# A change to a kernel

A Trainium2 kernel in Tile. Each change is traced through the code before it is run; then its result is given, and at the end why.

## The inputs

From the reference program:

~~~python
D_MODEL = 1024
BATCH = 1
SEQ = 512
DEPTH = 1
CHUNK = 64
HEAD_DIM = 64
H_SB = 8
H_CH = 8
W_SB = H_SB * HEAD_DIM
W_CH = H_CH * HEAD_DIM
MIX_WIDTH = W_SB + W_CH
LOOKBACK = 8
BAND = (LOOKBACK + 1) * CHUNK
REL_CLIP = 128
Q_BLOCK = 128
D_FF = 2816
PLE_DIM = 256
EPS = 1e-6
NEG_INF = -1e30
kernel_name = "hybrid_stickbreak_chunkattn_macaron_block"
_drawn_inputs = setup_inputs
def setup_inputs(seed: int = 0) -> dict:
    key = jax.random.key(seed)
    ks = jax.random.split(key, 24)
    f32 = jnp.float32
    def w(k, shape, fan_in):
        return jax.random.normal(k, shape, f32) * (fan_in ** -0.5)
    def gain(k, n):
        return 1.0 + 0.05 * jax.random.normal(k, (DEPTH, n), f32)
    return {
        "x": jax.random.normal(ks[0], (BATCH, SEQ, D_MODEL), f32),
        "p": jax.random.normal(ks[1], (DEPTH, BATCH, SEQ, PLE_DIM), f32),
        "g_ffn1_pre": gain(ks[2], D_MODEL),
        "g_ffn1_post": gain(ks[3], D_MODEL),
        "w_ffn1_gate": w(ks[4], (DEPTH, D_MODEL, D_FF), D_MODEL),
        "w_ffn1_up": w(ks[5], (DEPTH, D_MODEL, D_FF), D_MODEL),
        "w_ffn1_down": w(ks[6], (DEPTH, D_FF, D_MODEL), D_FF),
        "g_mix_pre": gain(ks[7], D_MODEL),
        "g_mix_post": gain(ks[8], D_MODEL),
        "w_in": w(ks[9], (DEPTH, D_MODEL, 3 * MIX_WIDTH), D_MODEL),
        "g_out_sb": gain(ks[10], W_SB),
        "g_out_ch": gain(ks[11], W_CH),
        "rel_bias": 0.02 * jax.random.normal(ks[12], (DEPTH, H_CH, 2 * REL_CLIP + 1), f32),
        "w_out": w(ks[13], (DEPTH, MIX_WIDTH, D_MODEL), MIX_WIDTH),
        "g_ffn2_pre": gain(ks[14], D_MODEL),
        "g_ffn2_post": gain(ks[15], D_MODEL),
        "w_ffn2_gate": w(ks[16], (DEPTH, D_MODEL, D_FF), D_MODEL),
        "w_ffn2_up": w(ks[17], (DEPTH, D_MODEL, D_FF), D_MODEL),
        "w_ffn2_down": w(ks[18], (DEPTH, D_FF, D_MODEL), D_FF),
        "w_ple_proj": w(ks[19], (DEPTH, PLE_DIM, D_MODEL), PLE_DIM),
        "w_ple_gate": w(ks[20], (DEPTH, D_MODEL, D_MODEL), D_MODEL),
        "g_ple_post": gain(ks[21], D_MODEL),
    }
def setup_inputs(seed=0):
    import zlib
    import numpy as np
    out = dict(_drawn_inputs(seed))
    spreads = {}
    factors = {'rel_bias': 8.0, 'g_ffn2_pre': 2.837, 'g_ffn2_post': 4.064, 'g_ple_post': 2.999}
    for name, (base, spread) in spreads.items():
        noise = np.random.default_rng([zlib.crc32(name.encode()), seed]).standard_normal(out[name].shape)
        drawn = base * np.exp(spread * noise) if base else spread * noise
        out[name] = __import__('jax').numpy.asarray(drawn.astype(out[name].dtype))
    for name, factor in factors.items():
        out[name] = (out[name] * factor).astype(out[name].dtype)
    return out
~~~

## The kernel

This version passes the check below. Parts that the changes do not touch are left out, as marked.

~~~python
from contextlib import ExitStack, contextmanager
import numpy as np
import concourse.bass as bass
import concourse.tile as tile
from concourse import mybir
from concourse._compat import with_exitstack
F32 = mybir.dt.float32
F32R = mybir.dt.float32r
I32 = mybir.dt.int32
AF = mybir.ActivationFunctionType
ALU = mybir.AluOpType
PSUM = bass.MemoryType.PSUM
P = 128
T = 512
HT = 256
D = 1024
KD = 8
DFF = 2816
KF = 22
EPS = 1e-6
LOOK = 3
RAW = 2
LAG_T = 3
LAG_AV = 5
START = 15
FILL = (2, 4, 3, 4, 3, 3, 2, 2, 4, 3, 2, 2, 3, 3, 2, 3, 4, 3, 2, 0, 4, 3, 2, 2, 2, 3, 4, 3, 4, 3, 3, 2, 3, 2, 1, 3, 3, 4, 4, 3, 2, 4, 2, 3, 3, 2, 4, 2, 3, 3, 1, 1, 1, 4, 3, 1, 3, 0, 0, 1, 0, 1, 1, 0, 1, 0, 0, 0, 0)
G_F1PRE, G_F1POST, G_MPRE, G_MPOST, G_F2PRE, G_F2POST, G_SB, G_CH = 0, 8, 16, 24, 32, 40, 48, 52
HALVES = ((0, HT), (HT, T))
PLAIN = 4
PAIRS = (KF - PLAIN) // 2
GROUPS = ((0, 8), (8, 16), (16, 22))
BUILD = 5
N1, Q1A, Q1B, NMA, NMB = (1, 16, 24), (9, 16), (8, 21), (34, 51), (68, 81)
QMA, QMB, N2A, N2B, Q2A, Q2B = (7, 13), (14, 21), (45, 73), (74, 77), (10, 17), (6, 11)
NO0, NO1 = (1, 6, 2), (7, 4)
DUP = True
ACT_SCALE = (0, 1)
B_AT, B_FIRST, NEXT_AT = 5, 0, (5, 7, 7, 7)
WARM = 10
TAIL_ROOT = 3
PLAN = (("v", 0, 0), ("v", 0, 1), ("qk", 2), ("qk", 3), ("v", 1, 0), ("qk", 4), ("qk", 5), ("qk", 6), ("v", 1, 1), ("qk", 7))
@with_exitstack
def block_kernel(ctx, tc, xT, pT, gains, ident_d, bias_d, wgu1, wst1, wd1, wqk, wv, wo, wgu2, wst2, wd2, wpp, wpg, gple, out):
    nc = tc.nc
    pe, act, dve, pool = nc.tensor, nc.scalar, nc.vector, nc.gpsimd
    cp = ctx.enter_context(tc.tile_pool(name="const", bufs=1))
    wp = ctx.enter_context(tc.tile_pool(name="wp", bufs=4))
    up = ctx.enter_context(tc.tile_pool(name="up", bufs=1))
    tp = ctx.enter_context(tc.tile_pool(name="tp", bufs=4))
    pp = ctx.enter_context(tc.tile_pool(name="pp", bufs=2, space=PSUM))
    ctx.enter_context(tc.manual_schedule(engines={mybir.EngineType.PE}))
    h = cp.tile([P, KD, T], F32, name="h")
    ident = cp.tile([P, P], F32, name="ident")
    ones = cp.tile([P, P], F32, name="ones")
    gt = cp.tile([P, 56], F32, name="gt")
    acc = cp.tile([P, T], F32, name="acc")
    Rpre = cp.tile([P, T], F32, name="Rpre")
    eps = cp.tile([P, 1], F32, name="eps")
    Rc, Rq, nRq = (cp.tile([P, 4], F32, name=q) for q in ("Rc", "Rq", "nRq"))
    def psum(tag, name, cols=T):
        return pp.tile([P, cols], F32, name=name, tag=tag, bufs=2)
    def tmp(name, tag):
        return tp.tile([P, T], F32, name=name, tag=f"t{tag}", bufs=1)
    def small(name):
        return tp.tile([P, 4], F32, name=name, tag=name.rstrip("01"), bufs=1)
    def gcol(base, k):
        return gt[:, base + k:base + k + 1]
    chunks = []
    def ffn_order():
        out = [("p", op, p) for op in (0, 1, 2, 4, 3, 6, 5) for p in range(2)]
        ends = {(k1 - PLAIN) // 2 - 1: g for g, (_, k1) in enumerate(GROUPS)}
        for p in range(2, PAIRS + 1):
            seq = [(0, p), (1, p), (6, p - 1), (2, p), (5, p - 1), (4, p), (3, p)]
            out += [("p", op, q) for op, q in seq if q < PAIRS and (q > 1 or p > 2)]
            if p < PAIRS and p - 1 in ends:
                out += [("d", ends[p - 1], m) for m in range(KD)]
        return out
    ffn_steps = ffn_order()
    def ffn_chunks(w_gu, w_st, w_d, first=0):
        chunks.extend((w_gu[c], 1024) for c in range(first, 4 + 2 * PLAIN - 4))
        for kind, a, b in ffn_steps:
            if kind == "p":
                chunks.append((w_st[b], (a, b)))
            else:
                chunks.append((w_d[a, b], (GROUPS[a][1] - GROUPS[a][0]) * P))
        chunks.extend((w_d[2, m], (GROUPS[2][1] - GROUPS[2][0]) * P) for m in range(KD))
    ffn_chunks(wgu1, wst1, wd1)
    qk_chunks = [(wqk[g, i, j], 1024) for g in range(2) for i in range(4) for j in range(2)]
    v_chunks = [(wv[g, i, c], 1024) for g in range(2) for i in range(2) for c in range(2)]
    chunks.extend(qk_chunks[:4])
    for kind, *at in PLAN:
        if kind == "qk":
            chunks.extend(qk_chunks[2 * at[0]:2 * at[0] + 2])
        else:
            chunks.extend(v_chunks[4 * at[0] + 2 * at[1]:4 * at[0] + 2 * at[1] + 2])
    out_chunks = [(wo[g, c], 1024) for g in range(2) for c in range(4)]
    lead_chunks = [(wgu2[c], 1024) for c in range(4)]
    chunks.extend(out_chunks[:4 + B_FIRST] + lead_chunks + out_chunks[4 + B_FIRST:])
    lead_at = len(chunks) - 8 + B_FIRST
    ffn_chunks(wgu2, wst2, wd2, 4)
    chunks.append((pT, 1024))
    chunks.extend((wpp[c], 1024) for c in range(2))
    chunks.extend((wpg[c], 1024) for c in range(8))
    raws, splits = {}, {}
    pos, n_dma, n_split = [0], [0], [0]
    SUMS = {0: ("x", (0, 0), (1, 0)), 1: ("r", (0, 1), None), 2: ("x", None, (1, 1)), 3: ("x", None, (0, 1)),
            4: ("y", (1, 1), (1, 0)), 5: ("x", None, None), 6: ("y", None, None)}
    running = {}
    def emit_dma(cuts=1):
        i = n_dma[0]
        src, n = chunks[i]
        n_dma[0] += 1
        if isinstance(n, tuple):
            op, pair = n
            kind, block, _ = SUMS[op]
            if block is None:
                return
            r = wp.tile([P, 1024], F32, name=f"w{kind}{i}", tag=f"w{kind}", bufs=2)
            nc.sync.dma_start(out=r[:], in_=src[block[0], block[1]])
            if kind == "r":
                raws[i] = r
            else:
                running[kind, pair] = r
            return
        r = wp.tile([P, 1024], F32, name=f"wr{i}", tag="wr", bufs=RAW)
        for q in range(cuts):
            nc.sync.dma_start(out=r[:, q * n // cuts:(q + 1) * n // cuts], in_=src[:, q * n // cuts:(q + 1) * n // cuts])
        raws[i] = r
    apart = {lead_at + j: None for j in range(4)}
    def emit_split(cuts=1):
        i = n_split[0]
        src, n = chunks[i]
        n_split[0] += 1
        add = None
        if isinstance(n, tuple):
            op, pair = n
            kind, _, add = SUMS[op]
            r = raws.pop(i) if kind == "r" else running[kind, pair]
            n = 1024
        else:
            r = raws.pop(i)
        if i in apart:
            splits[i] = apart[i]()
            for q, (hi, lo) in enumerate(zip(*splits[i])):
                split_to(hi[:], lo[:], r[:, q * T:(q + 1) * T])
            return
        if i in late:
            hi, lo = late[i]()
        else:
            hi, lo = (wp.tile([P, 1024], F32R, name=f"w{q}{i}", tag=f"w{q}", bufs=4) for q in "hl")
# ... lines 151 to 154 left out
        splits[i] = (hi, lo)
        if add is not None:
            sum_in(r, src[add[0], add[1]])
    def sum_in(r, block):
        pool.dma_start(out=r[:], in_=block, accum_op=ALU.add)
    late = {}
    def ensure(i):
        i = min(i, len(chunks) - 1)
        while n_split[0] <= i:
            while n_dma[0] < min(n_split[0] + RAW, len(chunks)):
                emit_dma()
            emit_split()
    def get(look=LOOK):
        while pos[0] in apart:
            pos[0] += 1
        i = pos[0]
        pos[0] += 1
        ensure(i + look)
        return splits.pop(i)
    pending = []
    def at(n, fn):
        pending.append([n, fn])
    def mm3(ps, hi, lo, mh, ml, start, stop, skip=False):
        pe.matmul(ps, hi, mh, start=start, stop=False, skip_group_check=skip)
        pe.matmul(ps, hi, ml, start=False, stop=False, skip_group_check=skip)
        pe.matmul(ps, lo, mh, start=False, stop=stop, skip_group_check=skip)
        for item in list(pending):
            item[0] -= 1
            if item[0] == 0:
                pending.remove(item)
                item[1]()
    def chain(name, a, c0, c1, n, R, root=False):
        b0, b1 = c0 // P, c1 // P
        ps = psum("T", f"{name}_ss", 4)
        for b in range(b0, b1):
            pe.matmul(ps[:, b:b + 1], a[:, b * P:(b + 1) * P], ones[:, 0:1], start=True, stop=True)
        rsqrt(ps, b0, b1, n, R, root)
    def rsqrt(ps, b0, b1, n, R, root=False):
# ... lines 193 to 203 left out
        for it in range(2 if root else 0, 3):
            dst = R if it == 2 else y
            if b1 - b0 > 2:
                dve.tensor_tensor(t1[:, w], y[:, w], xh[:, w], ALU.mult)
                dve.tensor_tensor(t1[:, w], t1[:, w], y[:, w], ALU.mult)
                dve.scalar_tensor_tensor(dst[:, w], t1[:, w], 1.5, y[:, w], ALU.add, ALU.mult)
                continue
            for b in range(b0, b1):
                q = slice(b, b + 1)
# ... lines 213 to 216 left out
    def bcast(name, R, c0, c1, tag="T"):
        ps = psum(tag, f"{name}_rb")
        diag = tmp(f"{name}_dg", 3)
        for b in range(c0 // P, c1 // P):
            dg = diag[:, b * P:(b + 1) * P]
            if b % 2:
                dve.tensor_scalar(dg, ident[:], R[:, b:b + 1], None, ALU.mult)
            else:
                act.activation(dg, ident[:], AF.Copy, scale=R[:, b:b + 1])
            pe.matmul(ps[:, b * P:(b + 1) * P], ones[:], dg, start=True, stop=True)
        return ps
    def add_sq(name, src, first, c0, c1):
        if first:
            act.activation(acc[:, c0:c1], src, AF.Square)
        else:
            q = tmp(f"{name}_sq", 2)
            act.activation(q[:, c0:c1], src, AF.Square)
            dve.tensor_tensor(acc[:, c0:c1], acc[:, c0:c1], q[:, c0:c1], ALU.add)
    def split_to(hi, lo, src, g=None):
        if g is None:
            a = act.copy(hi, src)
            b = dve.tensor_tensor(lo, src, hi.bitcast(F32), ALU.subtract)
        else:
            a = act.activation(hi, src, AF.Copy, scale=g)
            b = dve.scalar_tensor_tensor(lo, src, g, hi.bitcast(F32), ALU.mult, ALU.subtract)
        return a.ins, b.ins
    marks = {}
    @contextmanager
    def behind(at):
        a, b = marks[at]
        with tc.issue_after(a), tc.issue_after(b):
            yield
    def split_h(u, k, c0, c1, gpre):
        return split_to(u[0][:, k, c0:c1], u[1][:, k, c0:c1], h[:, k, c0:c1], None if gpre is None else gcol(gpre, k))
    def squares(name, c0, c1):
        for k in range(KD):
            add_sq(f"{name}_{k}", h[:, k, c0:c1], k == 0, c0, c1)
    def both_squares(name):
        for hf, (c0, c1) in enumerate(HALVES):
            squares(f"{name}{hf}", c0, c1)
    def pre_norm(name, c0, c1, n_sum, n_bcast, root=True, then=None):
        def sums():
            chain(name, acc, c0, c1, D, Rc, root)
        def spread():
            ps = bcast(name, Rc, c0, c1)
            act.copy(Rpre[:, c0:c1], ps[:, c0:c1])
            if then is not None:
                then()
        at(n_sum, sums)
        at(n_bcast, spread)
    def post(name, f, c0, c1, n_sum, n_bcast, gpost, u=None, gpre=None, then=None):
        R = []
        def sums():
            R.append(small("post_R"))
            chain(name, acc, c0, c1, D, R[0], True)
        def spread():
            ps = bcast(name, R[0], c0, c1)
            for k in range(KD):
                t = tmp(f"{name}_t{k}", k % 2)
                dve.scalar_tensor_tensor(t[:, c0:c1], f[:, k, c0:c1], gcol(gpost, k), ps[:, c0:c1], ALU.mult, ALU.mult)
                dve.tensor_tensor(h[:, k, c0:c1], h[:, k, c0:c1], t[:, c0:c1], ALU.add)
                marks[name, k] = split_h(u, k, c0, c1, gpre)
            if then is not None:
                then()
        at(n_sum, sums)
        at(n_bcast, spread)
    def big(name, at, dtype=F32R):
        return up.tile([P, KD, T], dtype, name=name, tag=f"u{at}")
    def new_u(name, a, b):
        return [big(f"{name}_hi", a), big(f"{name}_lo", b)]
    def ffn_lead(name, u, halves, begin):
        pl = [psum("AB"[c // 2], f"{name}_pl{c}") for c in range(4)]
        lead, go = [], []
        begin(lambda: go[0]() if go else go.append(None))
        for hf, (c0, c1) in enumerate(halves):
            for j in range(4):
                if hf == 0:
                    if name == "f2":
                        ensure(lead_at + j)
                        lead.append(splits.pop(lead_at + j))
                    else:
                        lead.append(get())
                hi, lo = lead[j]
                for kk in range(2):
                    k = 2 * j + kk
                    for c in range(4):
                        if isinstance(hi, list):
                            wh, wl = hi[kk][:, c * P:(c + 1) * P], lo[kk][:, c * P:(c + 1) * P]
                        else:
                            q = (kk * 4 + c) * P
                            wh, wl = hi[:, q:q + P], lo[:, q:q + P]
                        mm3(pl[c][:, c0:c1], wh, wl, u[0][:, k, c0:c1], u[1][:, k, c0:c1], k == 0, k == KD - 1)
        return pl, go
    def ffn(name, u, sp, pl, go, gpre, sa, sb, fa):
        U, W = {}, {}
        def unit(nm, tag, bufs=1, dtype=F32):
            return sp.tile([P, 1024], dtype, name=f"{name}_{nm}", tag=tag, bufs=bufs)
        def half4(t):
            return t.rearrange("p (k c) -> p k c", k=4)
        def two(t):
            return t.rearrange("p (a c) -> p a c", a=2)
        def block(i, j):
            return W["un"][:, 4 * j:4 * j + 4, HT * i:HT * (i + 1)]
        def normed(i, j):
            if "un" not in W:
                W["un"] = big(f"{name}_un", fa, F32)
            for k in range(4 * j, 4 * j + 4):
                c = slice(HT * i, HT * (i + 1))
                dve.scalar_tensor_tensor(W["un"][:, k, c], h[:, k, c], gcol(gpre, k), Rpre[:, c], ALU.mult, ALU.mult)
        def operand(i, src):
            hi, lo = (half4(unit(f"U{i}{q}", f"U{i}{q}", 1, F32R)) for q in "hl")
            split_to(hi, lo, src)
            U[i] = hi, lo
        def work(q):
            W[q] = half4(unit(f"w{q}", "b", 3))
            return W[q]
        def s1():
            dve.tensor_tensor(work(1), block(1, 1), block(1, 0), ALU.subtract)
            operand(2, W[1])
        def s2():
            dve.scalar_tensor_tensor(work(2), W[1], -1.0, block(0, 0), ALU.mult, ALU.subtract)
        def s4():
            dve.scalar_tensor_tensor(work(4), W[2], -1.0, block(0, 1), ALU.mult, ALU.subtract)
            operand(4, W[4])
            operand(3, W[2])
        def s3():
            dve.tensor_tensor(work(3), block(0, 0), block(1, 0), ALU.subtract)
            operand(6, W[3])
        s, grp = {}, {}
        def s_tiles(m):
            if m < PLAIN:
                return [two(unit(f"s{q}{m}", f"s{q}{m}", 1, F32R)) for q in "hl"]
            g = next(g for g, (k0, k1) in enumerate(GROUPS) if k0 <= m < k1)
            if g not in grp:
                grp[g] = [big(f"{name}_s{q}{g}", at) for q, at in (("h", sa), ("l", sb))]
            k = m - GROUPS[g][0]
            return [t[:, k:k + 2, :] for t in grp[g]]
        def keep(m, b):
            hi, lo = s_tiles(m)
            split_to(hi, lo, b)
            for q in range(2):
                s[m + q] = hi[:, q, :], lo[:, q, :]
        plain_b = {}
        def plain(m, pg, pu):
            if m % 2 == 0:
                plain_b[m] = two(unit(f"b{m}", "b", 3))
            b = plain_b[m - m % 2][:, m % 2, :]
            t = tmp(f"{name}_a{m}", m % 2)
            dve.tensor_tensor(t[:], pg[:], Rpre[:], ALU.mult)
            act.activation(t[:], t[:], AF.Silu)
            dve.tensor_tensor(b, pu[:], Rpre[:], ALU.mult)
            dve.tensor_tensor(b, t[:], b, ALU.mult)
            if m % 2:
                keep(m - 1, plain_b[m - 1])
        steps = [lambda: (normed(0, 0), operand(0, block(0, 0))), lambda: (normed(0, 1), operand(1, block(0, 1))),
                 lambda: normed(1, 0), lambda: normed(1, 1), s1, s2, s4, s3, lambda: operand(5, block(1, 1))]
        def build():
            if steps:
                steps.pop(0)()
        def first():
            for c in range(2):
                plain(c, pl[2 * c], pl[2 * c + 1])
            for n in range(len(steps)):
                at(1 + BUILD * n, build)
        if go:
            first()
        go.append(first)
        for m in range(2, PLAIN):
            pair = []
            for c in range(2):
                hi, lo = get()
                ps = psum("zB"[m % 2], f"{name}_p{m}_{c}")
                for k in range(KD):
                    mm3(ps[:], hi[:, k * P:(k + 1) * P], lo[:, k * P:(k + 1) * P],
                        u[0][:, k, :], u[1][:, k, :], k == 0, k == KD - 1)
                pair.append(ps)
            plain(m, *pair)
        st = {}
        def product(op, p):
            d = st.setdefault(p, {})
            if op in (0, 1, 2):
                d["abc"[op]] = psum("ABz"[op], f"{name}_{'abc'[op]}{p}")
            a, ps = d["a"], d["abcacaa"[op]]
            while op not in U:
                build()
            hi, lo = get()
            uh, ul = U[op]
            for t in range(2):
                for k in range(4):
                    q = slice((4 * t + k) * P, (4 * t + k + 1) * P)
                    mm3(ps[:, t * HT:(t + 1) * HT], hi[:, q], lo[:, q], uh[:, k, :], ul[:, k, :],
                        op < 3 and t == 0 and k == 0, t == 1 and k == 3, skip=True)
            if op == 1:
                g0 = d["g0"] = tmp(f"{name}_g0{p}", p % 2)
                act.copy(g0[:], ps[:])
                dve.tensor_tensor(g0[:], a[:], g0[:], ALU.add)
                act.activation(g0[:], g0[:], AF.Silu)
            elif op == 2:
                d["y"] = sp.tile([P, T], F32, name=f"{name}_y{p}", tag="y", bufs=2)
                act.copy(d["y"][:], ps[:])
            elif op == 3:
                x = tmp(f"{name}_x{p}", 3)
                act.copy(x[:], d["c"][:])
                dve.tensor_tensor(x[:], a[:], x[:], ALU.add)
                d["bt"] = two(unit(f"b{PLAIN + 2 * p}", "b", 3))
                out(d["bt"][:, :, :HT], x, d["g0"])
            elif op == 6:
                dve.tensor_tensor(d["y"][:], a[:], d["y"][:], ALU.add)
            elif op == 5:
                g1 = tmp(f"{name}_g1{p}", 2)
                act.activation(g1[:], a[:], AF.Silu)
                out(d["bt"][:, :, HT:], d["y"], g1)
                keep(PLAIN + 2 * p, st.pop(p)["bt"])
        def out(dst, x, g):
            dve.scalar_tensor_tensor(dst, two(x), -1.0, two(g), ALU.mult, ALU.mult)
        def down(ps, w, g, c0, c1, ks=None, last=True):
            hi, lo = w
            k0, k1 = GROUPS[g]
            for k in ks or range(k0, k1):
                q = slice((k - k0) * P, (k - k0 + 1) * P)
                sh, sl = s[k]
                mm3(ps[:, c0:c1], hi[:, q], lo[:, q], sh[:, c0:c1], sl[:, c0:c1],
                    k == k0, k == k1 - 1, skip=ks is not None)
        def f_out(ps, m, c0, c1):
            dve.tensor_tensor(f[:, m, c0:c1], f[:, m, c0:c1], ps[:, c0:c1], ALU.add)
            add_sq(f"{name}_f{m}_{c0}", f[:, m, c0:c1], m == 0, c0, c1)
        f = None
        for kind, x, y in ffn_steps:
            if kind == "p":
                if (x, y) == (5, PAIRS - 1):
                    break
                product(x, y)
                continue
            if f is None:
                f = big(f"{name}_f", fa, F32)
            ps = psum("B", f"{name}_d{x}{y}")
            down(ps, get(), x, 0, T)
            if x == 0:
                act.copy(f[:, y, :], ps[:])
            else:
                dve.tensor_tensor(f[:, y, :], f[:, y, :], ps[:], ALU.add)
        early, final = range(GROUPS[2][0], KF - 2), range(KF - 2, KF)
        for j in range(3):
            late[pos[0] + KD - 2 + j] = lambda j=j: [unit(f"last{j}{q}", f"U{j}{q}", 1, F32R) for q in "hl"]
        ps = [psum(tag, f"{name}_d2{y}") for y, tag in enumerate("BBz")]
        product(5, PAIRS - 1)
        w = []
        for y in range(3):
            w.append(get())
            down(ps[y], w[y], 2, 0, T, early)
        for y in range(KD - 3):
            if y < 3:
                down(ps[y], w[y], 2, 0, T, final)
            else:
                ps.append(psum("Az"[y % 2], f"{name}_d2{y}"))
                down(ps[y], get(), 2, 0, T)
            f_out(ps[y], y, 0, T)
        last = [get() for _ in range(3)]
        ensure(pos[0] + 3)
        def tail(hf):
            c0, c1 = HALVES[hf]
            for j in range(3):
                m = KD - 3 + j
                ps = psum("Az"[(m + hf) % 2], f"{name}_dt{m}_{hf}")
                down(ps, last[j], 2, c0, c1)
                f_out(ps, m, c0, c1)
        tail(0)
        return f, tail
    dve.memset(ones[:], 1.0)
    pool.memset(eps[:], EPS)
    warm = psum("T", "warm", P)
    act.copy(tmp("table", 0)[:, 0:1], eps[:])
    for _ in range(WARM):
        pe.matmul(warm[:], ones[:], ones[:], start=True, stop=True)
    u = new_u("u1", 0, 1)
    for j in range(4):
        nc.sync.dma_start(out=h[:, 2 * j, :], in_=xT[2 * j * P:(2 * j + 1) * P, :])
        if j == 0:
            nc.sync.dma_start(out=gt[:], in_=gains)
        if j < RAW:
            emit_dma(2 if j == 0 else 1)
        nc.sync.dma_start(out=h[:, 2 * j + 1, :], in_=xT[(2 * j + 1) * P:(2 * j + 2) * P, :])
        for k in (2 * j, 2 * j + 1):
            split_h(u, k, 0, T, G_F1PRE)
            if j == 0 and k == 0:
                emit_split(2)
        if j:
            ensure(j)
        else:
            nc.sync.dma_start(out=ident[:], in_=ident_d)
    for base in (G_F1POST, G_F2POST):
        dve.tensor_scalar(gt[:, base:base + 8], gt[:, base:base + 8], 0.5, None, ALU.mult)
    def begin_f1(done):
        at(N1[0], lambda: squares("n1", 0, T))
        pre_norm("n1", 0, T, *N1[1:], root=False, then=done)
    pl, go = ffn_lead("f1", u, [(0, T)], begin_f1)
    with tc.tile_pool(name="s1", bufs=1, reuse_waits="tile") as sp:
        f, tail = ffn("f1", u, sp, pl, go, G_F1PRE, 0, 1, 2)
        um = new_u("um", 0, 1)
        post("q1a", f, 0, HT, *Q1A, G_F1POST, um, G_MPRE)
        tail(1)
    with tc.tile_pool(name="mx", bufs=1, reuse_waits="tile") as mp:
        vt = {}
        qk_w = [get(3 - j) for j in range(4)]
        pq = [psum("Az"[c // 2], f"pj00{c}") for c in range(4)]
        post("q1b", f, HT, T, *Q1B, G_F1POST, um, G_MPRE, then=lambda: both_squares("nm"))
        pre_norm("nma", 0, HT, *NMA)
        pre_norm("nmb", HT, T, *NMB, then=lambda: first_heads())
        for hf, (c0, c1) in enumerate(HALVES):
            order = [(k, c) for k in range(KD) for c in range(4)]
            if hf:
                order[16:] = [(k, c) for c in range(4) for k in range(4, KD)]
            for k, c in order:
                hi, lo = qk_w[c]
                mm3(pq[c][:, c0:c1], hi[:, k * P:(k + 1) * P], lo[:, k * P:(k + 1) * P],
                    um[0][:, k, c0:c1], um[1][:, k, c0:c1], k == 0, k == KD - 1)
        def first_heads():
            dve.tensor_scalar(Rq[:], Rc[:], 0.125, None, ALU.mult)
            dve.tensor_scalar(nRq[:], Rc[:], -0.125, None, ALU.mult)
            qks[0], qks[1] = qk_out(0, 0, pq[:2]), qk_out(0, 1, pq[2:])
        def qk_out(g, i, pss):
            top, bot = slice(0, 64), slice(64, P)
            def tile_(name):
                return mp.tile([P, T], F32R, name=f"{name}{g}{i}", tag=name, bufs=2)
            qd, ql, ks = ((tile_(f"{q}0"), tile_(f"{q}1")) for q in ("qd", "ql", "ks"))
            for r, other in enumerate((bot, top)):
                pool.memset(ql[r][other, :].bitcast(F32), 0.0)
            for j, ps in enumerate(pss):
                src = ps
                if g or j:
# ... lines 547 to 551 left out
                dst = ks if j else qd
                for r, (own, other) in enumerate(((top, bot), (bot, top))):
                    act.copy(dst[r][own, :], src[own, :])
                    if j == 0 and DUP:
                        nc.scalar.dma_start(out=dst[r][other, :].bitcast(F32), in_=dst[r][own, :].bitcast(F32))
                    elif j == 0:
                        act.copy(dst[r][other, :], src[own, :])
                for r, (own, other) in enumerate(((top, bot), (bot, top))):
                    lo = ks[r][other, :] if j else ql[r][own, :]
                    dve.tensor_tensor(lo, src[own, :], dst[r][own, :].bitcast(F32), ALU.subtract)
            return qd, ql, ks
        qks = {}
        def project(s):
            g, i = divmod(s, 4)
            pss = []
            for j in range(2):
                hi, lo = get()
                ps = psum("A", f"pj{g}{i}{j}")
                for k in range(KD):
                    mm3(ps[:], hi[:, k * P:(k + 1) * P], lo[:, k * P:(k + 1) * P],
                        um[0][:, k, :], um[1][:, k, :], k == 0, k == KD - 1)
                    if k < KD - 1:
                        yield
                pss.append(ps)
                if j == 1:
                    qks[s] = qk_out(g, i, pss)
                yield
        def values(g, i, tag):
            t = mp.tile([P, 4, 4, 2, 64], F32R, name=f"v{g}{i}", tag="v", bufs=3)
            vt[g, i] = t
            w = [get(), get()]
            for tb in range(4):
                pv = psum(tag, f"pv{g}{i}_{tb}", HT)
                for k in range(KD):
                    hi, lo = w[k // 4]
                    q = slice((k % 4) * HT, (k % 4 + 1) * HT)
                    mm3(pv[:], um[0][:, k, tb * P:(tb + 1) * P], um[1][:, k, tb * P:(tb + 1) * P],
                        hi[:, q], lo[:, q], k == 0, k == KD - 1)
                    if k == KD - 1:
# ... lines 591 to 596 left out
        def scores(g, hd, qi, qk):
            qd, ql, ks = qk
            r = hd % 2
            w = T - qi * P
            ps = psum("z", f"z{g}{hd}{qi}")
            pe.matmul(ps[:, :w], qd[r][:, qi * P:(qi + 1) * P], ks[r][:, qi * P:], start=True, stop=False)
            pe.matmul(ps[:, :w], ql[r][:, qi * P:(qi + 1) * P], ks[r][:, qi * P:], start=False, stop=True)
            return ps, w
        def a_tile(g, hd, qi):
            return mp.tile([P, T - qi * P], F32, name=f"a{g}{hd}{qi}", tag=f"a{qi}", bufs=2)
        def weights_sb(hd, qi, qk):
            ps, w = scores(0, hd, qi, qk)
            nm = f"{hd}{qi}"
            be = mp.tile([P, T], F32, name=f"be{nm}", tag="be", bufs=2)
            fa = mp.tile([P, T], F32, name=f"fa{nm}", tag="fa", bufs=2)
# ... lines 612 to 622 left out
        def weights_ch(hd, qi, qk):
            if qi == 0:
                bias_t[hd] = mp.tile([P, T], F32, name=f"bi{hd}", tag="fa", bufs=2)
# ... lines 626 to 629 left out
            zb = mp.tile([P, T], F32, name=f"zb{nm}", tag="be", bufs=2)
            a = a_tile(1, hd, qi)
            mx, sm = (tp.tile([P, 1], F32, name=f"{q}{nm}", tag=q, bufs=2) for q in ("mx", "sm"))
# ... lines 633 to 641 left out
        def turn(g, hd, j, aw):
            w = (j + 1) * P
            pt = psum("T", f"pt{g}{hd}{j}")
            for qi in range(j + 1):
                pe.transpose(pt[:, qi * P:(qi + 1) * P], aw[qi][:, (j - qi) * P:(j - qi + 1) * P], ident[:])
            th = mp.tile([P, T], F32R, name=f"th{g}{hd}{j}", tag="th", bufs=3)
            tl = mp.tile([P, T], F32R, name=f"tl{g}{hd}{j}", tag="tl", bufs=3)
            split_to(th[:, :w], tl[:, :w], pt[:, :w], None)
            return th, tl
        def attend(g, hd, j, th, tl):
# ... lines 652 to 662 left out
            if hd == 0:
                o_raw[g] = mp.tile([P, 4, T], F32, name=f"oraw{g}", tag="v" if g else "ob", bufs=3 if g else 1)
# ... lines 665 to 670 left out
        def norm_a(g):
            o_R[g] = small(f"Ro{g}")
            chain(f"no{g}", acc, 0, T, 512, o_R[g], root=g == 1)
        def norm_b(g):
            ps = bcast(f"no{g}", o_R[g], 0, T, "T")
            if g:
                halves = [mp.tile([P, 2, 2, T], F32R, name=f"oB{q}", tag=tag, bufs=n) for q, (tag, n) in enumerate((("v", 3), ("ob", 1)))]
                o_n[g] = [(halves[i // 2][:, i % 2, 0], halves[i // 2][:, i % 2, 1]) for i in range(4)]
                rb = ps
            else:
                o = big("oA", 2)
                o_n[g] = [(o[:, i, :], o[:, 4 + i, :]) for i in range(4)]
                rb = tmp("no0_r", 0)
                act.copy(rb[:], ps[:])
            return rb
        def norm_c(g, i, rb):
            t = o_raw[g][:, i, :]
            dve.scalar_tensor_tensor(t, t, gcol(G_CH if g else G_SB, i), rb[:], ALU.mult, ALU.mult)
            split_to(*o_n[g][i], t)
        pw, w_o, mix_f = {}, {}, []
        def w_out(m, ps, kk, c0, c1, start, stop):
            hi, lo = w_o[m // 2, kk]
            for k in range(4):
                q = ((m % 2) * 4 + k) * P
                oh, ol = o_n[kk][k]
                mm3(ps, hi[:, q:q + P], lo[:, q:q + P], oh[:, c0:c1], ol[:, c0:c1],
                    start and k == 0, stop and k == 3, skip=True)
                yield
        def mix_out(m, hf):
            f = mix_f[0]
            c0, c1 = HALVES[hf]
            if m < 2:
                ps = psum("T", f"pw{m}{hf}")[:, c0:c1]
            else:
                ps = pw[m][:, c0:c1]
# ... lines 706 to 713 left out
        def lead_tiles(j):
            t = [mp.tile([P, T], F32R, name=f"lead{j}{q}", tag=tags[j][q], bufs=tags[j][4]) for q in range(4)]
            return t[:2], t[2:]
        def w_out_a():
            for m in range(8):
                if m % 2 == 0:
                    w_o[m // 2, 0] = get(0)
                if m == B_AT:
                    for c in range(B_FIRST):
                        w_o[c, 1] = get(0)
                    for j in range(4):
                        apart[lead_at + j] = lambda j=j: lead_tiles(j)
                    ensure(lead_at + 3)
                pw[m] = psum("AABz"[m // 2], f"pw{m}")
                yield from w_out(m, pw[m][:], 0, 0, T, True, m < 2)
                if m < 2:
                    act.copy(mix_f[0][:, m, :], pw[m][:])
        def fill(n):
            for _ in range(n):
                next(work, None)
        def work_list():
            for n, (kind, *at) in enumerate(PLAN):
                yield from project(*at) if kind == "qk" else values(*at, "A" if n else "B")
            mix_f.append(big("fm", 0, F32))
            yield from w_out_a()
        work = work_list()
        items, turned = {}, {}
        fill(START)
        for n in range(64 + LAG_AV):
            if n < 64:
# ... lines 744 to 746 left out
                if qi == 0:
                    aw = []
                aw.append((weights_ch if g else weights_sb)(hd, qi, qks[s]))
                items[n] = (g, hd, qi, aw)
            if 0 <= n - LAG_T < 64:
# ... lines 752 to 769 left out
            norm_c(1, i, rb)
        fill(100)
        for c in range(B_FIRST, 4):
            w_o[c, 1] = get(0)
        f, u = mix_f[0], new_u("u2", 1, 2)
        for m in range(8):
            mix_out(m, 0)
        post("qma", f, 0, HT, *QMA, G_MPOST, u, G_F2PRE)
        for m in range(8):
            mix_out(m, 1)
        def prefetch(i, k):
            with behind(("qmb", k)):
                ensure(i)
        for i, k in enumerate(NEXT_AT):
            at(40, lambda i=pos[0] + i, k=k: prefetch(i, k))
        def begin_f2(done):
            post("qmb", f, HT, T, *QMB, G_MPOST, u, G_F2PRE, then=lambda: both_squares("n2"))
            pre_norm("n2a", 0, HT, *N2A)
            pre_norm("n2b", HT, T, *N2B, then=done)
        pl, go = ffn_lead("f2", u, HALVES, begin_f2)
    with tc.tile_pool(name="s2", bufs=1, reuse_waits="tile") as sp:
        f, tail = ffn("f2", u, sp, pl, go, G_F2PRE, 1, 2, 0)
        hs = new_u("hs", 1, 2)
        post("q2a", f, 0, HT, *Q2A, G_F2POST, hs)
        tail(1)
    with tc.tile_pool(name="pl", bufs=1, reuse_waits="tile") as lp:
        e = lp.tile([P, 4, D], F32, name="e")
        ht = lp.tile([P, 4, D], F32, name="ht")
        gb = lp.tile([P, D], F32, name="gb")
        sums = lp.tile([P, 16], F32, name="sums")
        nc.sync.dma_start(out=gb[:], in_=gple.partition_broadcast(P))
        post("q2b", f, HT, T, *Q2B, G_F2POST, hs)
        ph, pl_ = get()
        for fh in range(2):
            hi, lo = get()
            for tb in range(4):
                ps = psum("ABz"[(4 * fh + tb) % 3], f"pe{fh}{tb}")
                for k in range(2):
                    q = slice(k * T + tb * P, k * T + (tb + 1) * P)
                    mm3(ps[:], ph[:, q], pl_[:, q], hi[:, k * T:(k + 1) * T], lo[:, k * T:(k + 1) * T], k == 0, k == 1)
                act.copy(e[:, tb, fh * T:(fh + 1) * T], ps[:])
        def gate(ps, w, tb, k, c0=0, c1=T):
            hi, lo = w[k // 2]
            q = slice(k % 2 * T + c0, k % 2 * T + c1)
            t = slice(tb * P, (tb + 1) * P)
            mm3(ps[:, c0:c1], hs[0][:, k, t], hs[1][:, k, t], hi[:, q], lo[:, q], k == 0, k == KD - 1)
        def gate_out(ps, fh, tb, c0=0, c1=T, final=False, gx=None):
            cols = slice(fh * T + c0, fh * T + c1)
            x = e[:, tb, cols]
# ... lines 819 to 823 left out
            sq = sums[:, i:i + 1]
            if final:
                dve.tensor_tensor_reduce(q[:, c0:c1], x, x, 1.0, sums[:, tb:tb + 1], ALU.mult, ALU.add, sq)
            else:
                act.activation(q[:, c0:c1], x, AF.Square, accum_out=sq)
                if fh:
                    dve.tensor_tensor(sums[:, tb:tb + 1], sums[:, tb:tb + 1], sq, ALU.add)
            return lambda: dve.tensor_tensor(x if gx is None else gx[:, c0:c1], x, gb[:, cols], ALU.mult)
        def turn_h(tb, c):
            ps = psum("z", f"ht{tb}{c}")
            for k in range(4):
                pe.transpose(ps[:, k * P:(k + 1) * P], h[:, 4 * c + k, tb * P:(tb + 1) * P], ident[:])
            act.copy(ht[:, tb, c * T:(c + 1) * T], ps[:])
        ws = [get() for _ in range(4)]
        for hf in range(2):
            pg = [psum("AB"[q], f"pg{hf}{q}") for q in range(2)]
            for q in range(4):
                at(18 + 4 * q, lambda t=(2 * hf + q // 2, q % 2): turn_h(*t))
            for k in range(KD):
                for q in range(2):
                    gate(pg[q], ws, 2 * hf + q, k)
            for q in range(2):
                gate_out(pg[q], 0, 2 * hf + q)()
        ws = [get() for _ in range(4)]
        for tb in range(4):
            R = small("post_R")
            gx = lp.tile([P, T], F32, name=f"gx{tb}", tag="gx", bufs=2)
            for c0, c1 in HALVES if tb == 3 else ((0, T),):
                ps = psum("AB"[tb % 2], f"pg2{tb}{c0}")
                for k in range(KD):
                    gate(ps, ws, tb, k, c0, c1)
                gate_out(ps, 1, tb, c0, c1, c0 > 0, gx)()
            rsqrt(sums[:, 12:16] if tb == 3 else sums[:, 0:4], tb, tb + 1, D, R, root=tb >= TAIL_ROOT)
            for c0, c1 in ((0, T), (T, D)) if tb < 3 else ((0, T), (T, T + HT), (T + HT, D)):
                src = e[:, tb, c0:c1] if c0 < T else gx[:, c0 - T:c1 - T]
                dve.scalar_tensor_tensor(e[:, tb, c0:c1], src, R[:, tb:tb + 1], ht[:, tb, c0:c1], ALU.mult, ALU.add)
                nc.sync.dma_start(out=out[tb * P:(tb + 1) * P, c0:c1], in_=e[:, tb, c0:c1])
_ARGS = ["xT", "pT", "gains", "ident", "bias", "wgu1", "wst1", "wd1", "wqk", "wv", "wo", "wgu2", "wst2", "wd2", "wpp", "wpg", "gple"]
def _cols(g):
    return np.asarray(g).reshape(-1, P).T
def _gate_up(a, b):
    w = np.stack([np.asarray(a)[0], np.asarray(b)[0]])
    w = w.reshape(2, KD, P, KF, P)
    lead = w[:, :, :, :2].reshape(2, 4, 2, P, 2, P).transpose(1, 3, 2, 4, 0, 5).reshape(4, P, KD * P)
    rest = w[:, :, :, 2:PLAIN].transpose(3, 0, 2, 1, 4).reshape(2 * PLAIN - 4, P, KD * P)
    w = w[:, :, :, PLAIN:].reshape(2, 2, 4, P, PAIRS, 2, P).transpose(4, 0, 1, 3, 5, 2, 6)
    return np.concatenate([lead, rest]), w.reshape(PAIRS, 2, 2, P, KD * P)
def _down(w):
    w = np.asarray(w)[0].reshape(KF, P, KD, P)
    a = np.zeros((3, KD, P, 8, P), np.float32)
    for g, (k0, k1) in enumerate(GROUPS):
        a[g, :, :, :k1 - k0] = w[k0:k1].transpose(2, 1, 0, 3)
    return a.reshape(3, KD, P, 8 * P)
def _bias_tiles(rel):
    r = np.arange(P)[:, None]
    c = np.arange(T)[None, :]
    idx = np.clip(c - r, -128, 128) + 128
    idx = np.where((c < 64) & (r >= 64), 257, idx)
    tab = np.concatenate([np.asarray(rel)[0], np.full((8, 1), -1e30, np.float32)], axis=1)
    return tab[:, idx]
# ... lines 884 to 911 left out
def kernel(**inputs):
# ... lines 913 to 917 left out
    for name in _ARGS:
        a = np.ascontiguousarray(laid[name])
        arrays[f"in_{name}_dram"] = a
        args.append(nc.dram_tensor(f"in_{name}_dram", a.shape, mybir.dt.from_np(a.dtype), kind="ExternalInput").ap())
    args.append(nc.dram_tensor("out_0_dram", (T, D), F32, kind="ExternalOutput").ap())
# ... lines 923 to 927 left out
~~~

## The check

Each version is built for the chip and then run in the instruction-level simulator with its race detector on. The run must end, and the outputs must be finite and agree with the reference within bounds. A version can fail by a data race, a semaphore race, a deadlock, NaN or inf, wrong values, a read of memory that it has not written, or a refusal by the build. The simulator fills memory that was never written with NaN and refuses most reads of bytes that still belong to an earlier tile. Tile gives a tile its slot at its first write; tiles of one tag take their slots in the order in which the code first writes them, while other ready work may be reordered; a deadlock over slots is found when the kernel is built.

## Change 1, to the kernel above

~~~diff
--- before.py
+++ after.py
@@ -30,8 +30,9 @@
 PAIRS = (KF - PLAIN) // 2
 GROUPS = ((0, 8), (8, 16), (16, 22))
 BUILD = 5
-N1, Q1A, Q1B, NMA, NMB = (1, 16, 24), (9, 16), (8, 21), (34, 51), (68, 81)
-QMA, QMB, N2A, N2B, Q2A, Q2B = (7, 13), (14, 21), (45, 73), (74, 77), (10, 17), (6, 11)
+LAST = 5
+N1, Q1A, Q1B, NMA, NMB = (1, 25, 35), (13, 20), (8, 21), (34, 51), (68, 81)
+QMA, QMB, N2A, N2B, Q2A, Q2B = (7, 13), (14, 21), (45, 66), (74, 81), (14, 21), (6, 11)
 NO0, NO1 = (1, 6, 2), (7, 4)
 DUP = True
 ACT_SCALE = (0, 1)
@@ -73,8 +74,13 @@
             seq = [(0, p), (1, p), (6, p - 1), (2, p), (5, p - 1), (4, p), (3, p)]
             out += [("p", op, q) for op, q in seq if q < PAIRS and (q > 1 or p > 2)]
             if p < PAIRS and p - 1 in ends:
-                out += [("d", ends[p - 1], m) for m in range(KD)]
-        return out
+                down = [("d", ends[p - 1], m) for m in range(KD)]
+                if p == 2:
+                    out[-2:-2] = down[:1]
+                    del down[0]
+                out += down
+        early = [("e", 2, m) for m in range(KD - LAST)]
+        return out[:-2] + [early[0], out[-2], early[1], out[-1]] + early[2:]
     ffn_steps = ffn_order()
     def ffn_chunks(w_gu, w_st, w_d, first=0):
         chunks.extend((w_gu[c], 1024) for c in range(first, 4 + 2 * PLAIN - 4))
@@ -83,7 +89,7 @@
                 chunks.append((w_st[b], (a, b)))
             else:
                 chunks.append((w_d[a, b], (GROUPS[a][1] - GROUPS[a][0]) * P))
-        chunks.extend((w_d[2, m], (GROUPS[2][1] - GROUPS[2][0]) * P) for m in range(KD))
+        chunks.extend((w_d[2, m], (GROUPS[2][1] - GROUPS[2][0]) * P) for m in range(KD - LAST, KD))
     ffn_chunks(wgu1, wst1, wd1)
     qk_chunks = [(wqk[g, i, j], 1024) for g in range(2) for i in range(4) for j in range(2)]
     v_chunks = [(wv[g, i, c], 1024) for g in range(2) for i in range(2) for c in range(2)]
@@ -287,7 +293,7 @@
     def ffn_lead(name, u, halves, begin):
         pl = [psum("AB"[c // 2], f"{name}_pl{c}") for c in range(4)]
         lead, go = [], []
-        begin(lambda: go[0]() if go else go.append(None))
+        begin(lambda: go and go[0](), lambda: go[1]() if go else go.append(None))
         for hf, (c0, c1) in enumerate(halves):
             for j in range(4):
                 if hf == 0:
@@ -373,24 +379,17 @@
         def build():
             if steps:
                 steps.pop(0)()
-        def first():
+        def half():
+            build()
+            build()
+        def whole():
             for c in range(2):
                 plain(c, pl[2 * c], pl[2 * c + 1])
             for n in range(len(steps)):
                 at(1 + BUILD * n, build)
         if go:
-            first()
-        go.append(first)
-        for m in range(2, PLAIN):
-            pair = []
-            for c in range(2):
-                hi, lo = get()
-                ps = psum("zB"[m % 2], f"{name}_p{m}_{c}")
-                for k in range(KD):
-                    mm3(ps[:], hi[:, k * P:(k + 1) * P], lo[:, k * P:(k + 1) * P],
-                        u[0][:, k, :], u[1][:, k, :], k == 0, k == KD - 1)
-                pair.append(ps)
-            plain(m, *pair)
+            whole()
+        go.extend([half, whole])
         st = {}
         def product(op, p):
             d = st.setdefault(p, {})
@@ -440,43 +439,51 @@
         def f_out(ps, m, c0, c1):
             dve.tensor_tensor(f[:, m, c0:c1], f[:, m, c0:c1], ps[:, c0:c1], ALU.add)
             add_sq(f"{name}_f{m}_{c0}", f[:, m, c0:c1], m == 0, c0, c1)
-        f = None
+        def used(nm, i):
+            return lambda: [unit(f"{nm}{q}", f"U{i}{q}", 1, F32R) for q in "hl"]
+        base = pos[0] + 2 * (PLAIN - 2)
+        for n, (kind, _, y) in enumerate(ffn_steps):
+            if kind == "e":
+                late[base + n] = used(f"e{y}", y)
+        for j, i in enumerate((3, 4, 6, 5, 0)):
+            late[base + len(ffn_steps) + j] = used(f"last{j}", i)
+        for m in range(2, PLAIN):
+            pair = []
+            for c in range(2):
+                hi, lo = get()
+                ps = psum("zB"[m % 2], f"{name}_p{m}_{c}")
+                for k in range(KD):
+                    mm3(ps[:], hi[:, k * P:(k + 1) * P], lo[:, k * P:(k + 1) * P],
+                        u[0][:, k, :], u[1][:, k, :], k == 0, k == KD - 1)
+                pair.append(ps)
+            plain(m, *pair)
+        f, head = None, []
+        early, final = range(GROUPS[2][0], KF - 2), range(KF - 2, KF)
         for kind, x, y in ffn_steps:
             if kind == "p":
-                if (x, y) == (5, PAIRS - 1):
-                    break
                 product(x, y)
                 continue
             if f is None:
                 f = big(f"{name}_f", fa, F32)
-            ps = psum("B", f"{name}_d{x}{y}")
-            down(ps, get(), x, 0, T)
+            w, ps = get(), psum("B" if kind == "d" else "BBz"[y], f"{name}_d{x}{y}")
+            if kind == "e":
+                down(ps, w, x, 0, T, early)
+                head.append((ps, w))
+                continue
+            down(ps, w, x, 0, T)
             if x == 0:
                 act.copy(f[:, y, :], ps[:])
             else:
                 dve.tensor_tensor(f[:, y, :], f[:, y, :], ps[:], ALU.add)
-        early, final = range(GROUPS[2][0], KF - 2), range(KF - 2, KF)
-        for j in range(3):
-            late[pos[0] + KD - 2 + j] = lambda j=j: [unit(f"last{j}{q}", f"U{j}{q}", 1, F32R) for q in "hl"]
-        ps = [psum(tag, f"{name}_d2{y}") for y, tag in enumerate("BBz")]
-        product(5, PAIRS - 1)
-        w = []
-        for y in range(3):
-            w.append(get())
-            down(ps[y], w[y], 2, 0, T, early)
-        for y in range(KD - 3):
-            if y < 3:
-                down(ps[y], w[y], 2, 0, T, final)
-            else:
-                ps.append(psum("Az"[y % 2], f"{name}_d2{y}"))
-                down(ps[y], get(), 2, 0, T)
-            f_out(ps[y], y, 0, T)
-        last = [get() for _ in range(3)]
+        for y, (ps, w) in enumerate(head):
+            down(ps, w, 2, 0, T, final)
+            f_out(ps, y, 0, T)
+        last = [get() for _ in range(LAST)]
         ensure(pos[0] + 3)
         def tail(hf):
             c0, c1 = HALVES[hf]
-            for j in range(3):
-                m = KD - 3 + j
+            for j in range(LAST):
+                m = KD - LAST + j
                 ps = psum("Az"[(m + hf) % 2], f"{name}_dt{m}_{hf}")
                 down(ps, last[j], 2, c0, c1)
                 f_out(ps, m, c0, c1)
@@ -506,7 +513,7 @@
             nc.sync.dma_start(out=ident[:], in_=ident_d)
     for base in (G_F1POST, G_F2POST):
         dve.tensor_scalar(gt[:, base:base + 8], gt[:, base:base + 8], 0.5, None, ALU.mult)
-    def begin_f1(done):
+    def begin_f1(half, done):
         at(N1[0], lambda: squares("n1", 0, T))
         pre_norm("n1", 0, T, *N1[1:], root=False, then=done)
     pl, go = ffn_lead("f1", u, [(0, T)], begin_f1)
@@ -782,9 +789,9 @@
                 ensure(i)
         for i, k in enumerate(NEXT_AT):
             at(40, lambda i=pos[0] + i, k=k: prefetch(i, k))
-        def begin_f2(done):
+        def begin_f2(half, done):
             post("qmb", f, HT, T, *QMB, G_MPOST, u, G_F2PRE, then=lambda: both_squares("n2"))
-            pre_norm("n2a", 0, HT, *N2A)
+            pre_norm("n2a", 0, HT, *N2A, then=half)
             pre_norm("n2b", HT, T, *N2B, then=done)
         pl, go = ffn_lead("f2", u, HALVES, begin_f2)
     with tc.tile_pool(name="s2", bufs=1, reuse_waits="tile") as sp:
~~~

### Trace

1. Hunks in order.
 - Constants: `LAST = 5`; `N1` (1,25,35), `Q1A` (13,20), `N2A` (45,66), `N2B` (74,81), `Q2A` (14,21). These are mm3 counts at which callbacks fire; they touch acc, Rc, Rpre and PSUM tag T.
 - `ffn_order`: one "d" step moves ahead of (4,2),(3,2), and "e" steps 0..2 are mixed with (6,8),(5,8). Chunk order and PSUM tags B, z.
 - `ffn_chunks`: the tail keeps chunks 3..7.
 - `ffn_lead`: `begin` gets two callbacks.
 - `ffn`: `first` becomes `half` and `whole`; the plain loop moves below the `late` table.
 - `late`: e0..e2 and last0..4 take tags U0,U1,U2 and U3,U4,U6,U5,U0 (one slot each).
 - Step loop, head loop, and a `tail` over five columns; PSUM B, z, A.
 - `begin_f1`, `begin_f2`: signatures, and `then=half` on n2a.

2. Order list. The start has 14 steps for pairs 0 and 1. At p=2 the filter leaves (0,2),(1,2),(2,2),(4,2),(3,2); `out[-2:-2] = down[:1]` puts d(0,0) after (2,2). It reads s[0..7]; s[4..7] come from `keep` at (5,0),(5,1), both earlier. A middle trip, p=6, appends eight d(1,m) after (5,5), which made s[14],s[15]. The end is (0,8),(1,8),(6,7),(2,8),(5,7),(4,8),(3,8),e0,(6,8),e1,(5,8),e2. "e" with `early` reads s[16..19], last made at (5,7); `final` reads s[20],s[21], made at (5,8). Each source precedes its reader.

3. Chunks against gets. ffn emits 4 plain chunks, the steps, then 5 tail chunks. The code gets 4, one per step, then `LAST` = 5. `base = pos[0] + 2 * (PLAIN - 2)` is pos+4, the first step. For f1, pos is 4 and base 8, while splits at that point reach only index 6, so no late entry is registered too late. In f2 the four `prefetch` calls reach pos+3, also below base.

4. Do the late tiles overwrite U operands still to be read? Number (0,8) as 0: e0=7, e1=9, e2=11, last0..4 = 12..16. A get at i splits i+3 before its own products. e0 is split at get 4 (U0 last read at 0); e1 at 6 (U1 at 1); e2 at 8 (U2 at 3); last0 at 9 (U3 at 6); last1 at 10 (U4 at 5); last2 at 11 (U6 at 8); last3 at 12 (U5 at 10). last4 is split at get 13, after the head loop's `down(ps, w, 2, 0, T, final)` has read e0. The one-slot tags hold.

5. PSUM of the head: e0, e1 in B, e2 in z. b7 and b8 were read by `act.copy(g0[:], ps[:])`; c8 was copied out at op 3. Each head has its own bank, so its open group is not cleared by another's start. The head tiles are read by `f_out` before `tail` needs z again.

6. f1 callbacks. The lead runs 4·2·4 = 32 mm3. The sum fires at 25; the broadcast at 35, the third mm3 of plain m=2, when `go.extend([half, whole])` has run, so `go[1]()` is `whole`. m=2 writes tag z; tag B, held by pl[2] and pl[3], is first wanted at mm3 49. `plain(2, ...)` comes after 48, with Rpre written at 35. f1 closes. Tag b also fits: b0 is kept inside `whole`; b2, W1 and W2 fill three slots, and W4 comes after mm3 64, when b2 has been kept.

7. f2 callbacks, same count. `begin_f2` registers everything before the lead, and the lead runs 2 halves · 4 · 2 · 4 = 64 mm3. n2a spreads at 66, the second mm3 of plain m=2: `half` runs steps 0 and 1, which read h and Rpre in columns 0..255 only, both written. "un" takes tag u0 from "fm", last read by qmb at 21. That part holds.

8. n2b spreads at 81. Plain m=2 uses mm3 65..72 (c=0) and 73..80 (c=1); `plain(m, *pair)` is then called at once. It does `dve.tensor_tensor(t[:], pg[:], Rpre[:], ALU.mult)` over all 512 columns. Is Rpre[256:512] already the n2b factor? `act.copy(Rpre[:, c0:c1], ps[:, c0:c1])` for n2b is traced only after mm3 81. So plain(2) and plain(2+1's partner multiply by Rpre for `pu`) use the mixer's older factors there: finite and wrong. The old 77 lay inside m=2, before this read. The parenthesis above needs a correction: it is only m=2's own gate and up products that read the stale half; m=3 is called after mm3 96 and sees the new one.

9. mm3 81 itself. It is the first of m=3, c=0, with `ps = psum("zB"[m % 2], ...)`, tag B, two buffers. Who holds B? `pl = [psum("AB"[c // 2], ...)]` gives pl[2] and pl[3] both slots. Their only readers are in `whole`, `plain(c, pl[2 * c], pl[2 * c + 1])` at c=1. `whole` is the `then` of n2b's spread, called from the `pending` loop after the three matmuls of mm3 81.

10. Can another order rescue it? `tc.manual_schedule(engines={mybir.EngineType.PE})` keeps PE in written order. `bcast` issues `pe.matmul(ps[:, b * P:(b + 1) * P], ones[:], dg, ...)` for n2b behind mm3 81. The chain: mm3 81's first matmul needs a B slot; that needs the read of pl[2] or pl[3] by plain(1); the read of pl[2] multiplies by `Rpre[:]`, as does that of pl[3]; Rpre's second half, in trace order, waits for the copy from the n2b broadcast; the broadcast matmul stands behind mm3 81 on PE. This closes a cycle. DVE and ACT reordering cannot break it, since the blocked link is PE's fixed order.

11. Is the sum callback at 74 able to help? `chain` there writes only Rc; the spread is a separate `at(n_bcast, spread)`. `build()` calls release no B tile. Tag T, used by the broadcast, is free; the slot that mm3 81 lacks is one of tag B. The layout of rsqrt is left out, but it allocates nothing that could release pl.

12. Remaining places: Q1A (13,20) fires inside `tail(1)`'s 5·6 = 30 mm3, and Q2A (14,21) likewise. h and um are complete before their readers. These do no harm.

13. Ranking. The stale Rpre half would give wrong values if the program ran, but the cycle over tag B is certain for any schedule and is met when slots are assigned during the build. The forecast is a deadlock found at build, at the first matmul of f2's plain m=3.

Verdict before the run: it deadlocks (chance of passing: 4 in 100).

### Result

The version deadlocked.

~~~text
DeadlockException: Deadlock detected!
Tile wy153_8061 (needed by I-8062, InstDMACopy from kernel.py::125) is waiting for a slot of tag 'wy' of pool 'wp' (bufs=2); all of that tag's slots are held by wy141_7668, wy142_7704.
Tile wx149_7926 (needed by I-7927, InstDMACopy from kernel.py::125) is waiting for a slot of tag 'wx' of pool 'wp' (bufs=2); all of that tag's slots are held by wx135_7279, wx136_7425.
Tile wr150_7957 (needed by I-7958, InstDMACopy from kernel.py::125) is waiting for a slot of tag 'wr' of pool 'wp' (bufs=2); all of that tag's slots are held by wr137_7478, wr138_7540.
Tile f2_p3_0_7485 (needed by I-7486, InstMatmult from kernel.py::184) is waiting for a slot of tag 'B' of pool 'pp' (bufs=2); all of that tag's slots are held by f2_pl2_7033, f2_pl3_7034.
Tile wh137_7542 (needed by I-7544, InstTensorCopy from kernel.py::159) is waiting for a slot of tag 'wh' of pool 'wp' (bufs=4); all of that tag's slots are held by wh133_7275, wh134_7281, wh135_7427, wh136_7480.
If the tiles on a line above must be live at the same time, raise bufs= for their tag or give some of them another tag.
  line 930, in kernel: with tile.TileContext(nc, schedule_with_timeline_sim=True) as tc:
~~~

## Trying a fix

Steps 8 to 10 found this fault. `f2_p3_0` waits for a slot of tag 'B' held by `f2_pl2` and `f2_pl3`, whose reads in `whole` stand behind count 81 of `N2B`. The `wx`, `wy`, `wr` and `wh` lines are backlog. Count 80 also cures `plain(2)`'s stale factors.

~~~diff
--- before.py
+++ after.py
@@ -33,5 +33,5 @@
 LAST = 5
 N1, Q1A, Q1B, NMA, NMB = (1, 25, 35), (13, 20), (8, 21), (34, 51), (68, 81)
-QMA, QMB, N2A, N2B, Q2A, Q2B = (7, 13), (14, 21), (45, 66), (74, 81), (14, 21), (6, 11)
+QMA, QMB, N2A, N2B, Q2A, Q2B = (7, 13), (14, 21), (45, 66), (74, 80), (14, 21), (6, 11)
 NO0, NO1 = (1, 6, 2), (7, 4)
 DUP = True
~~~

Count 80 is the last `mm3` of f2's plain m=2, so the broadcast, the copy into `Rpre` and `whole` are all traced before `plain(2)` and before m=3 asks for tag B. The remaining steps then fire at 81, 86, 91, 96, 101, 106 and 111; W4 at 101 follows `keep` of b2 at 96, so tag b's three slots suffice. The late tiles and `Q2A` in the tail remain a small risk, since f2's end was never reached. Chance of passing: 88 in 100.

The patched version passed the check.

The run confirms that count 80 of `N2B` ends the deadlock over tag B, and f2 now builds and agrees with the reference; the patched version was not run on a chip. The patch cures the fault and gives up one count of the change's delay. That the `wx`, `wy`, `wr` and `wh` lines are backlog is inferred, as is the stale-factor fault. The other new counts were not tested alone.

## Why change 1 failed

The rule comes from the code: tag "B" has two slots, and PE keeps its written order under `tc.manual_schedule(engines={mybir.EngineType.PE})`, so what frees a slot must not depend on a PE instruction written behind the matmul that asks for it. A second rule covers values: `Rpre[256:512]` must be written, in trace order, before `plain(2)` reads it.

In the first kernel, the spread at 77 of `N2B` fell inside plain m=2 and met both rules.

On a chip. The build stops while the instructions are being ordered, so no program exists and nothing reaches a chip.

The trace in hindsight. Steps 9 and 10 decided the deadlock, and they hold. Step 8 found the stale factors; its words on "plain(2+1's partner" are false, and the step itself corrects them: only m=2's products read the stale half. Step 1 is false in "These are mm3 counts" as far as it takes in `LAST = 5`, which is a number of output columns, and in naming only acc, Rc, Rpre and tag T: the callbacks of `post` also write `h` and the operand tiles `u`. Step 11 is false in "`chain` there writes only Rc": `chain` also takes a tag T tile and writes it by matmul; that does not touch tag B. Step 11's remark on what rsqrt allocates rests on lines partly left out.

The second fault, in step 8, follows from the code but was not run, since the build stopped. The patched version does not have it: the spread fires within mm3 80, before `plain(m, *pair)` is called. Its pass also shows that the late tiles and head banks of steps 4 and 5 hold for this check.

To carry over. When a callback's matmul count is moved, count the matmuls of each phase and confirm that the callback freeing a PSUM slot fires before the first matmul in fixed PE order that needs that slot, and before any traced read of the values it writes.
